# A change to a kernel

A Trainium2 kernel in Tile. Each change is traced through the code before it is run; then its result is given, and at the end why.

## The inputs

From the reference program:

~~~python
D_MODEL = 1024
BATCH = 1
SEQ = 512
DEPTH = 2
N_MIXERS = 2
N_S5_LAYERS = (DEPTH + 1) // 2
N_ATTN_LAYERS = DEPTH // 2
S5_GROUP = 16
S5_GROUPS = D_MODEL // S5_GROUP
S5_STATE = 64
S5_DT_MIN = 1e-3
S5_DT_MAX = 1e-1
S5_EIG_CLIP = -1e-4
ATTN_HEAD_DIM = 64
ATTN_HEADS = D_MODEL // (2 * ATTN_HEAD_DIM)
Q_BLOCK = 128
REL_BUCKETS = 32
REL_MAX_DIST = 128
D_FF = 2816
CONV_WIDTH = 3
NORM_EPS = 1e-6
SUBLN_EPS = 1e-5
kernel_name = "hybrid_s5_diffattn_convffn_encoder"
_drawn_inputs = setup_inputs
def setup_inputs(seed: int = 0) -> dict:
    key = jax.random.key(seed)
    ks = jax.random.split(key, 32)
    nA, nB = N_S5_LAYERS, N_ATTN_LAYERS
    G, P, C = S5_GROUPS, S5_STATE, S5_GROUP
    D, F, dh = D_MODEL, D_FF, ATTN_HEAD_DIM
    nrm = jax.random.normal
    f32 = jnp.float32
    lam_im_base = jnp.pi * jnp.arange(P, dtype=f32)
    return {
        "x": nrm(ks[0], (BATCH, SEQ, D), f32),
        "rel_bias": 0.5 * nrm(ks[1], (REL_BUCKETS, ATTN_HEADS), f32),
        "norm_mix_g": 1.0 + 0.02 * nrm(ks[2], (DEPTH, D), f32),
        "norm_ffn_g": 1.0 + 0.02 * nrm(ks[3], (DEPTH, D), f32),
        "final_norm_g": 1.0 + 0.02 * nrm(ks[4], (D,), f32),
        "s5_lambda_re": -0.5 + 0.01 * nrm(ks[5], (nA, 2, G, P), f32),
        "s5_lambda_im": lam_im_base + 0.01 * nrm(ks[6], (nA, 2, G, P), f32),
        "s5_log_step": jax.random.uniform(ks[7], (nA, 2, G), f32,
                                          minval=math.log(S5_DT_MIN), maxval=math.log(S5_DT_MAX)),
        "s5_b_re": nrm(ks[8], (nA, 2, G, P, C), f32) * (0.5 / C) ** 0.5,
        "s5_b_im": nrm(ks[9], (nA, 2, G, P, C), f32) * (0.5 / C) ** 0.5,
        "s5_c_re": nrm(ks[10], (nA, 2, G, C, P), f32) * (0.5 / P) ** 0.5,
        "s5_c_im": nrm(ks[11], (nA, 2, G, C, P), f32) * (0.5 / P) ** 0.5,
        "s5_d": nrm(ks[12], (nA, D), f32),
        "s5_glu_w": nrm(ks[13], (nA, D, D), f32) * D ** -0.5,
        "s5_glu_b": 0.01 * nrm(ks[14], (nA, D), f32),
        "attn_w_qkv": nrm(ks[15], (nB, D, 3 * D), f32) * D ** -0.5,
        "attn_lambda_q1": 0.1 * nrm(ks[16], (nB, dh), f32),
        "attn_lambda_k1": 0.1 * nrm(ks[17], (nB, dh), f32),
        "attn_lambda_q2": 0.1 * nrm(ks[18], (nB, dh), f32),
        "attn_lambda_k2": 0.1 * nrm(ks[19], (nB, dh), f32),
        "attn_subln_g": 1.0 + 0.02 * nrm(ks[20], (nB, 2 * dh), f32),
        "attn_w_o": nrm(ks[21], (nB, D, D), f32) * D ** -0.5,
        "ffn_w_up": nrm(ks[22], (DEPTH, D, 2 * F), f32) * D ** -0.5,
        "ffn_conv_w": nrm(ks[23], (DEPTH, CONV_WIDTH, 2 * F), f32) * CONV_WIDTH ** -0.5,
        "ffn_conv_b": 0.01 * nrm(ks[24], (DEPTH, 2 * F), f32),
        "ffn_w_down": nrm(ks[25], (DEPTH, F, D), f32) * F ** -0.5,
    }
def setup_inputs(seed=0):
    import zlib
    import numpy as np
    out = dict(_drawn_inputs(seed))
    spreads = {}
    factors = {'norm_ffn_g': 2.976,
     'final_norm_g': 24.284,
     's5_lambda_re': 200.0,
     's5_glu_b': 8.0,
     'attn_subln_g': 84.306,
     'ffn_conv_b': 4.931,
     's5_lambda_im': 24.32,
     's5_log_step': 25.515,
     's5_b_re': 33.728,
     's5_b_im': 33.56,
     's5_c_re': 33.704,
     's5_c_im': 33.4}
    for name, (base, spread) in spreads.items():
        noise = np.random.default_rng([zlib.crc32(name.encode()), seed]).standard_normal(out[name].shape)
        drawn = base * np.exp(spread * noise) if base else spread * noise
        out[name] = __import__('jax').numpy.asarray(drawn.astype(out[name].dtype))
    for name, factor in factors.items():
        out[name] = (out[name] * factor).astype(out[name].dtype)
    return out
~~~

## The kernel

This version passes the check below. Parts that the changes do not touch are left out, as marked.

~~~python
import math
from contextlib import ExitStack
import numpy as np
import concourse.bass as bass
import concourse.tile as tile
from concourse import mybir
from concourse._compat import with_exitstack
F32 = mybir.dt.float32
F32R = mybir.dt.float32r
I32 = mybir.dt.int32
AF = mybir.ActivationFunctionType
ALU = mybir.AluOpType
AX = mybir.AxisListType
PSUM = bass.MemoryType.PSUM
D = 1024
T = 512
NF = 22
LAMBDA_INIT = 0.8 - 0.6 * math.exp(-0.3 * 1)
# ... lines 19 to 27 left out
C_GLUB, C_MIX1, C_FFN0, C_FFN1, C_FIN, C_CW, C_CB, C_SUB = 0, 8, 16, 24, 32, 40, 304, 392
# ... lines 29 to 31 left out
def trunk(ctx, tc, xs, xt, sp, bx, cx, sv, vec, lamv, biasw, wglu, wup, wdn, wv, wqk, wo, out):
    nc = tc.nc
    V, S, G, PE, SY = nc.vector, nc.scalar, nc.gpsimd, nc.tensor, nc.sync
    def pool(name, bufs, side=None, space=None):
        kw = dict(name=name, bufs=bufs, reuse_waits="tile")
        if side:
            kw["side"] = side
        if space:
            kw["space"] = space
        return tc.alloc_tile_pool(**kw)
    ctx.enter_context(tc.manual_schedule())
    const = pool("const", 1, "left")
    hup = pool("hup", 1, "left")
    ap_ = pool("arena", 4, "left")
    def arena(dt, shape, name):
        return ap_.tile(shape, dt, tag="A", name=name)
    u = hup.tile([128, 64, 64], F32, tag="hu", name="u")
    s5c = pool("s5c", 1, "left")
    spt = s5c.tile([128, 3, 64], F32, name="spt")
    sct = s5c.tile([128, 192], F32, name="sct")
# ... lines 52 to 58 stand in the diff
    cpool = pool("cpool", 1, "right")
    cxt = cpool.tile([128, 2, 2048 + 16], F32, name="cxt")
    PR = cpool.tile([128, 8, 128], F32, name="PR")
    PI = cpool.tile([128, 8, 128], F32, name="PI")
    vs = pool("vs", 1, "right")
    bxt = arena(F32, [128, 2, 2048], "bxt")
    SY.dma_start(out=spt, in_=sp)
    SY.dma_start(out=svt, in_=sv)
    for i in range(4):
        SY.dma_start(out=u[:, 16 * i:16 * i + 16], in_=xs[:, 1024 * i:1024 * i + 1024])
# ... lines 69 to 75 stand in the diff
    bd = svt[:, 96:224]
    ident = svt[:, 224:352]
    ones = const.tile([128, 1], F32, name="ones")
    V.memset(ones, 1.0)
    units = [(wglu[i], 2048) for i in range(4)]
    def ffn_units(l):
        us = [(wup[l, j], 2048) for j in range(12)]
        us += [(wdn[l, m], 1408) for m in range(8)]
        us += [(wup[l, j], 2048) for j in range(12, 22)]
        us += [(wdn[l, 8 + m], 1408) for m in range(8)]
# ... lines 86 to 96 stand in the diff
            self.raw, self.hl, self.nd, self.ns, self.cur = {}, {}, 0, 0, -1
        def dma(self):
            i = self.nd
            if i < len(units):
                src, n = units[i]
                r = self.rawp.tile([128, 2048], F32, tag="raw", name=f"raw{i}")
                SY.dma_start(out=r[:, 0:n], in_=src)
                self.raw[i] = r
                self.nd += 1
        def split(self, half):
            i = self.ns
            if i >= len(units):
                return
            n = units[i][1]
            if half == 0:
                self.hl[i] = (
                    self.whl.tile([128, 2048], F32R, tag="hi", name=f"hi{i}"),
                    self.whl.tile([128, 2048], F32R, tag="lo", name=f"lo{i}"),
                )
            h0, h1 = (0, n // 256 * 128) if half == 0 else (n // 256 * 128, n)
            hi, lo = self.hl[i]
            S.activation(hi[:, h0:h1], self.raw[i][:, h0:h1], AF.Copy)
            V.tensor_tensor(lo[:, h0:h1], self.raw[i][:, h0:h1], hi[:, h0:h1].bitcast(F32), op=ALU.subtract)
            if half == 1:
                del self.raw[i]
                self.ns += 1
        def start(self):
            self.cur += 1
            while self.nd < min(self.cur + 3, len(units)):
                self.dma()
            return self.hl.pop(self.cur)
    ws = WStream()
    def rsqrt(dst, src, tmp, iters=3):
        V.tensor_scalar(dst.bitcast(I32), src.bitcast(I32), -0.5, 1597463007.0, op0=ALU.mult, op1=ALU.add)
        for _ in range(iters):
            V.tensor_tensor(tmp, dst, dst, op=ALU.mult)
            V.scalar_tensor_tensor(tmp, tmp, -0.5, src, op0=ALU.mult, op1=ALU.mult)
            V.scalar_tensor_tensor(dst, tmp, 1.5, dst, op0=ALU.add, op1=ALU.mult)
    def chains(*gens):
        live = list(gens)
# ... lines 137 to 143 left out
    sq = arena(F32, [128, 4096], "sq")
    tsc = arena(F32, [128, 4096], "tsc")
# ... lines 146 to 153 left out
    for i in range(4):
        S.activation(sq[:, 1024 * i:1024 * i + 1024], uf[:, 1024 * i:1024 * i + 1024], AF.Square)
    for i in range(8):
        PE.matmul(ssp, lhsT=bd, rhs=sq[:, 512 * i:512 * i + 512], start=(i == 0), stop=(i == 7))
    def gain(g0, g1):
        for gi in range(g0, g1):
            S.activation(u[:, gi], u[:, gi], AF.Copy, scale=gnu[:, gi:gi + 1])
    lre, lim, lst = spt[:, 0], spt[:, 1], spt[:, 2]
    def vexp(dst, z):
# ... lines 163 to 165 left out
        V.tensor_scalar(n, z, LOG2E, MAGIC, op0=ALU.mult, op1=ALU.add)
        yield
        V.tensor_scalar(n, n, MAGIC, None, op0=ALU.subtract)
        yield
        V.scalar_tensor_tensor(r, n, -LN2_HI, z, op0=ALU.mult, op1=ALU.add)
        yield
        V.scalar_tensor_tensor(r, n, -LN2_LO, r, op0=ALU.mult, op1=ALU.add)
        yield
        V.tensor_scalar(p, r, EXP_C[7], None, op0=ALU.mult)
        yield
        for k in range(6, 0, -1):
            V.scalar_tensor_tensor(p, p, EXP_C[k], r, op0=ALU.add, op1=ALU.mult)
            yield
        V.tensor_scalar(r.bitcast(I32), n, 127.0, 8388608.0, op0=ALU.add, op1=ALU.mult)
        yield
        V.scalar_tensor_tensor(dst, p, 1.0, r, op0=ALU.add, op1=ALU.mult)
        yield
    step, mag, ang, nn, rr, sh, cs, sn, zz = (tmp() for _ in range(9))
    nr, den, q1, q2, q3, q4 = (tmp() for _ in range(6))
    def ch_den():
        V.tensor_scalar(lre, lre, -1e-4, None, op0=ALU.min)
        yield
        V.tensor_tensor(q1, lre, lre, op=ALU.mult)
        yield
        V.tensor_tensor(q2, lim, lim, op=ALU.mult)
        yield
        V.tensor_tensor(den, q1, q2, op=ALU.add)
# ... lines 193 to 195 left out
    def ch_ang():
        V.tensor_tensor(ang, step, lim, op=ALU.mult)
        yield
        V.tensor_scalar(nn, ang, 1.0 / (2 * math.pi), MAGIC, op0=ALU.mult, op1=ALU.add)
        yield
        V.tensor_scalar(nn, nn, MAGIC, None, op0=ALU.subtract)
        yield
        V.scalar_tensor_tensor(rr, nn, -TWO_PI_1, ang, op0=ALU.mult, op1=ALU.add)
        yield
        V.scalar_tensor_tensor(rr, nn, -TWO_PI_2, rr, op0=ALU.mult, op1=ALU.add)
        yield
        V.scalar_tensor_tensor(rr, nn, -TWO_PI_3, rr, op0=ALU.mult, op1=ALU.add)
        yield
        V.tensor_scalar(rr, rr, PI_CLAMP, -PI_CLAMP, op0=ALU.min, op1=ALU.max)
        S.activation(sh, rr, AF.Sin, scale=0.5)
        S.activation(sn, rr, AF.Sin)
# ... lines 212 to 215 left out
        V.tensor_tensor(cs, sh, sh, op=ALU.mult)
        yield
        V.tensor_scalar(cs, cs, -2.0, 1.0, op0=ALU.mult, op1=ALU.add)
        yield
    def ch_mag():
        V.tensor_tensor(zz, step, lre, op=ALU.mult)
# ... lines 222 to 233 left out
    def cmul(orr, oi, ar, ai, br, bi, n, alt=0):
# ... lines 235 to 237 left out
        V.tensor_tensor(v[0], ar, br, op=ALU.mult)
        yield
        V.tensor_tensor(v[1], ai, bi, op=ALU.mult)
        yield
        V.tensor_tensor(v[2], ar, bi, op=ALU.mult)
        yield
        V.tensor_tensor(v[3], ai, br, op=ALU.mult)
        yield
        V.tensor_tensor(orr, v[0], v[1], op=ALU.subtract)
        yield
        V.tensor_tensor(oi, v[2], v[3], op=ALU.add)
        yield
    def pk(k, n=1):
        if n == 1:
            return PRh[:, k], PIh[:, k]
        return [x[:, k:k + 1].to_broadcast([128, n, 64]) for x in (PRh, PIh)]
    def ch_f():
        V.tensor_scalar(nr, PRh[:, 1], -1.0, None, op0=ALU.add)
# ... lines 256 to 258 left out
        V.tensor_tensor(q1, nr, lre, op=ALU.mult)
# ... lines 260 to 262 left out
        V.tensor_tensor(q2, nr, lim, op=ALU.mult)
        yield
        V.tensor_tensor(q1, q1, q3, op=ALU.add)
        yield
        V.tensor_tensor(q4, q4, q2, op=ALU.subtract)
# ... lines 268 to 280 left out
    def ftab(g4):
        f = F[g4] = ps1.tile([128, 2, 2, 8, 16], F32, tag="F", name="F", bufs=2)
        for dr in range(2):
            for ti, tab in enumerate((FRh, FIh)):
                src = tab[64 * dr:64 * dr + 64, :, g4 * 16:g4 * 16 + 16]
                if dr == 0:
                    src = src[:, ::-1]
                for ri in range(2):
                    dst = f[64 * ri:64 * ri + 64, dr, ti]
                    sg = 1.0 if ri + ti == 0 else -1.0
                    if g4 == 0 and dr == 1:
                        V.tensor_scalar(dst, src, sg, None, op0=ALU.mult)
                    else:
                        S.mul(dst, src, sg)
# ... lines 295 to 298 left out
    def tok():
        ss, ms, rt = tmp(), tmp(), tmp()
        V.tensor_reduce(ss, ssp.rearrange("p (g j) -> p j g", j=64), axis=AX.X, op=ALU.add)
        V.tensor_scalar(ms, ss, 1.0 / D, 1e-6, op0=ALU.mult, op1=ALU.add)
        rsqrt(rst, ms, rt)
    def unorm(c):
        ub = u[:, 8 * c:8 * c + 8]
        G.tensor_tensor(ub, ub, rst.unsqueeze(1).to_broadcast([128, 8, 64]), op=ALU.mult)
    ddg = vs.tile([128, 16, 16], F32, name="ddg")
    G.tensor_tensor(
        ddg, dq.unsqueeze(2).to_broadcast([128, 16, 16]), dmask.unsqueeze(1).to_broadcast([128, 16, 16]), op=ALU.mult
# ... lines 310 to 314 left out
    def bc(x, d0):
        return x[:, d0:d0 + 8].unsqueeze(2).to_broadcast([128, 8, 8, 16])
    def kbc(tab):
        return tab.rearrange("p k d -> p d k").unsqueeze(3).to_broadcast([128, 8, 8, 16])
# ... lines 319 to 322 left out
    def wbuild():
        for b4 in range(4):
            wt = arena(F32, [128, 2, 16, 8, 16], f"W{b4}")
            W.append(wt)
            for hf in range(2):
                for dr in range(2):
                    d0 = dr * 64 + (2 * b4 + hf) * 8
                    dst = wt[:, dr, hf * 8:hf * 8 + 8]
# ... lines 331 to 334 left out
                    G.tensor_tensor(dst, bc(X1, d0), kbc(a1), op=ALU.mult)
                    G.tensor_tensor(w2, bc(X2, d0), kbc(a2), op=ALU.mult)
                    G.tensor_tensor(dst, dst, w2, op=ALU.add)
                    yield
    wgen = wbuild()
    def in_mm(b, vts):
        p2, dr = divmod(b, 2)
        ips = ps1.tile([128, 4, 2, 64], F32, tag="ips", name="ips", bufs=1)
        for pl in range(4):
            for e in range(2):
                i = 2 * pl + e
                for ri in range(2):
                    PE.matmul(
# ... lines 348 to 353 left out
        S.copy(IZ[:, :, dr, :, p2 * 4:p2 * 4 + 4], ips.rearrange("p r i j -> p j i r"))
    def kt(p2, kq):
        ktp = ps1.tile([128, 2, 2, 128], F32, tag="k", name="ktp", bufs=2)
        for dr in range(2):
            for q in range(2):
                PE.transpose(ktp[:, dr, q], kq[:, dr, q], ident)
        for dr, kk in ((0, KF), (1, KB)):
            S.copy(
# ... lines 362 to 366 left out
    for b in range(18):
        p2, dr = divmod(b, 2)
        if b < 16:
            d0 = dr * 64 + p2 * 8
            f = F[p2 // 2]
            fl = (p2 % 2) * 8
            vb = vs.tile([128, 8, 8, 16], F32, tag="vb", name="vb", bufs=3)
            vb2 = ps1.tile([128, 8, 8, 16], F32, tag="vb2", name="vb2", bufs=1)
            V.tensor_tensor(vb, bc(Xb, d0), kbc(f[:, dr, 0, :, fl:fl + 8]), op=ALU.mult)
            V.tensor_tensor(vb2, bc(Yb, d0), kbc(f[:, dr, 1, :, fl:fl + 8]), op=ALU.mult)
            V.tensor_tensor(vb, vb, vb2, op=ALU.add)
            vtt[b] = []
        for q in range(2):
            if b < 16:
                vtp = ps1.tile([128, 4, 128], F32, tag="vtp", name="vtp", bufs=1)
                for i in range(4):
                    PE.transpose(vtp[:, i], vb[:, q * 4 + i].rearrange("p k c -> p (k c)"), ident)
                vt = vs.tile([128, 4, 128], F32, tag="vt", name="vt", bufs=4)
                S.copy(vt, vtp)
                vtt[b].append(vt)
            if q == 0 and 0 < b < 16:
                in_mm(b - 1, vtt.pop(b - 1))
        if b == 15:
            in_mm(15, vtt.pop(15))
        if b < 16:
            if dr == 0:
                kps = ps1.tile([128, 2, 2, 128], F32, tag="k", name="kps", bufs=2)
            for q in range(2):
                for i in range(4):
                    dg = d0 + q * 4 + i
                    PE.matmul(
# ... lines 398 to 404 left out
            if dr == 1:
                kq = vs.tile([128, 2, 2, 128], F32, tag="kq", name="kq", bufs=2)
                S.copy(kq, kps)
# ... lines 408 to 415 left out
            for _ in range(4):
                next(fgen, None)
        if b % 2 == 0 and b >= 2:
            kq = kqs[b // 2 - 1]
            V.tensor_tensor(kq[:, 0, :, 112:128], kq[:, 0, :, 112:128], kq[:, 1, :, 0:16], op=ALU.add)
            V.tensor_tensor(kq[:, 0, :, 112:128], kq[:, 0, :, 112:128], ddg[:, b - 2:b], op=ALU.add)
        if b % 2 == 1 and b >= 3:
            kt(b // 2 - 1, kqs.pop(b // 2 - 1))
        if b == 1:
            chains(cmul(*pk(3), *pk(1), *pk(2), 1), cmul(*pk(5), *pk(1), *pk(4), 1, alt=1))
            chains(cmul(PRh[:, 6:9], PIh[:, 6:9], PRh[:, 2:5], PIh[:, 2:5], *pk(4, 3), 3))
            for dr in range(2):
                for ri in range(2):
                    for tab, src in ((PR, PRh), (PI, PIh)):
                        G.tensor_scalar(tab[64 * ri:64 * ri + 64, :, 64 * dr:64 * dr + 64], src[64 * dr:64 * dr + 64, 1:9],
                                        -1.0 if tab is PI and ri == 0 else 1.0, None, op0=ALU.mult)
            for e in range(2):
                for dr in range(2):
                    rows = slice(64 * dr, 64 * dr + 64)
                    av, iv = (x[rows, 8].rearrange("p (r e) -> p r e", e=2)[:, :, e] for x in (PRh, PIh))
                    for c0, src, sg in ((32 * dr, av, 1.0), (64 + 64 * dr, iv, 1.0), (96 + 64 * dr, iv, -1.0)):
                        G.tensor_scalar(sct[64 * e:64 * e + 64, c0:c0 + 32], src, sg, None, op0=ALU.mult)
    for _ in wgen:
# ... lines 439 to 443 left out
    for t in range(8):
        SY.dma_start(out=TT[0:16 * (t + 1), t], in_=KF[16 * (7 - t):128])
        if t < 7:
            SY.dma_start(out=TT[16 * (t + 1):128, t], in_=KB[16:16 * (8 - t)])
# ... lines 448 to 450 left out
    S.copy(scp[:, 0:192], sct)
# ... lines 452 to 454 left out
    def intra(bk):
        yp = ps2.tile([128, 4, 8, 16], F32, tag="yp", name="yp", bufs=5)
        yb[bk] = yp
        for pl in range(4):
            for e in range(2):
                gi = (bk * 4 + pl) * 2 + e
                PE.matmul(yp[64 * e:64 * e + 64, pl], lhsT=u[:, gi], rhs=TT[:, :, gi], start=(pl == 0), stop=False,
# ... lines 462 to 464 left out
    for bk in range(NB, 8):
        intra(bk)
        S.copy(ys[bk - NB], yb.pop(bk))
# ... lines 468 to 472 left out
    def out_half(bk, half, dr):
        yp = yb[bk]
        j0 = 32 * half
        for pl in range(4):
            pr = bk * 4 + pl
            for e in range(2):
                gl = (pr % 8) * 2 + e
                r0 = 64 * e + j0
                PE.matmul(yp[r0:r0 + 32, pl], lhsT=IZ[:, j0:j0 + 32, dr, e, pr], rhs=W[pr // 8][:, dr, gl],
                          start=False, stop=True, skip_group_check=True, tile_position=(0, r0))
    for s in range(64):
        sl = s % 8
        cur = St[:, sl]
        if s < 63:
# ... lines 487 to 492 left out
            for dr in range(2):
                V.tensor_tensor(acc[dr], cur[:, dr], ARt[:, dr].unsqueeze(1).to_broadcast([128, 2, 32]), op=ALU.mult)
                V.tensor_tensor(scr0[:, dr], cur[:, dr, ::-1], AIt[:, dr], op=ALU.mult)
            for dr in range(2):
                V.tensor_tensor(acc[dr], acc[dr], scr0[:, dr], op=ALU.add)
            for dr in range(2):
                j = s if dr == 0 else 63 - s
                V.tensor_tensor(nx[:, dr], acc[dr], IZ[:, j, dr], op=ALU.add)
        if sl == 7:
            b8 = s - 7
            for dr in range(2):
                for e in range(2):
                    for ri in range(2):
                        src = St[64 * e:64 * e + 64, :, dr, ri]
                        if dr == 0:
                            dst = IZ[64 * ri:64 * ri + 64, b8:b8 + 8, dr, e]
                        else:
                            dst = IZ[64 * ri:64 * ri + 64, 56 - b8:64 - b8, dr, e]
                            src = src[:, ::-1]
                        S.copy(dst, src)
# ... lines 513 to 518 left out
    ws.rawp = pool("raw", 2, "right")
    ws.whl = pool("whl", 2, "right")
    ws.dma()
    ws.dma()
# ... lines 523 to 528 left out
    def out_fin(bk):
        if bk >= NB:
            yb[bk] = ps2.tile([128, 4, 8, 16], F32, tag="yp", name="yp", bufs=5)
            for pl in range(4):
                pr = bk * 4 + pl
                for dr in range(2):
                    for e in range(2):
                        PE.matmul(yb[bk][64 * e:64 * e + 64, pl], lhsT=IZ[:, :, dr, e, pr],
# ... lines 537 to 545 left out
        src = yb.pop(bk).rearrange("p r t c -> p t r c")
        if bk >= NB:
            V.tensor_tensor(dst, src, ys[bk - NB].rearrange("p r t c -> p t r c"), op=ALU.add)
        elif bk % 2 == 0:
            S.copy(dst, src)
        else:
            V.tensor_copy(dst, src)
    def gelu(blk):
        Y = Yt.pop(blk)
        if blk % 2 == 0:
            gx[blk // 2] = arena(F32R, [128, 4, 2, 512], f"gx{blk}")
        for e in range(2):
            tr = ps2.tile([128, 64, 8], F32, tag="yp", name="tr", bufs=5)
            for t in range(8):
                PE.transpose(tr[:, :, t], Y[64 * e:64 * e + 64, t].rearrange("p r c -> p (r c)"),
                             ident[64 * e:64 * e + 64, 64 * e:64 * e + 64])
            gt = syp.tile([128, 512], F32, tag="yy", name="gt")
            S.activation(gt, tr.rearrange("p j t -> p (j t)"), AF.Gelu_apprx_tanh)
            ghi, glo = ghl(e * 4 + blk)
            S.activation(ghi, gt, AF.Copy)
            V.tensor_tensor(glo, gt, ghi.bitcast(F32), op=ALU.subtract)
    for blk in range(4):
# ... lines 568 to 571 left out
        if blk == 1:
            ws.split(0)
            ws.split(1)
    gelu(3)
    h = hup.tile([128, 8, 512], F32, tag="hu", name="h")
    for i in range(2):
        SY.dma_start(out=h[:, 4 * i:4 * i + 4], in_=xt[:, 2048 * i:2048 * i + 2048].rearrange("p (m t) -> p m t", t=512))
# ... lines 579 to 584 left out
    xhi = xnp.tile([128, 8, 512], F32R, name="xhi")
    xlo = xnp.tile([128, 8, 512], F32R, name="xlo")
    psd = [None]
    def mm3(ps, wh, wl, xh, xl, first, last):
        PE.matmul(ps, lhsT=wh, rhs=xh, start=first, stop=False)
        PE.matmul(ps, lhsT=wh, rhs=xl, start=False, stop=False)
        PE.matmul(ps, lhsT=wl, rhs=xh, start=False, stop=last)
    ssum = [None]
    def norm_part(m, gcol, first, split=True):
        sqt = wk.tile([128, 512], F32, tag="sqt", name="sqt", bufs=1)
        S.activation(sqt, h[:, m], AF.Square)
        if first:
            ssum[0] = wk.tile([128, 512], F32, tag="ssum", name="ssum", bufs=1)
            G.tensor_copy(ssum[0], sqt)
        else:
            G.tensor_tensor(ssum[0], ssum[0], sqt, op=ALU.add)
        if split:
# ... lines 602 to 623 stand in the diff
    for un in range(4):
        wh, wl = ws.start()
        for ml in range(2):
            m = 2 * un + ml
            ws.split(ml)
            ps = psd[0].tile([128, 512], F32, tag="mm", name="ps", bufs=6)
            for ki, k in enumerate(korder):
                ghi, glo = ghl(k)
                o = (ml * 8 + k) * 128
                mm3(ps, wh[:, o:o + 128], wl[:, o:o + 128], ghi, glo, ki == 0, ki == 7)
            th = gl.tile([128, 512], F32, tag="th", name="th", bufs=2)
            S.activation(th, ps, AF.Tanh, bias=hb[:, m:m + 1], scale=0.5)
            ghi, glo = ghl(m)
            gs = gl.tile([128, 512], F32, tag="gs", name="gs", bufs=2)
            G.tensor_tensor(gs, ghi.bitcast(F32), glo.bitcast(F32), op=ALU.add)
            V.scalar_tensor_tensor(th, th, 1.0, gs, op0=ALU.add, op1=ALU.mult)
            V.scalar_tensor_tensor(h[:, m], th, 0.5, h[:, m], op0=ALU.mult, op1=ALU.add)
            norm_part(m, C_FFN0, m == 0)
    if DBG:
        SY.dma_start(out=DBG["h1"], in_=h.rearrange("p m t -> p (m t)"))
    gl.release()
    def ffn(l, next_gcol, split_next, hook):
        fp = pool(f"ffn{l}", 1, "left")
        tpb = [fp.tile([128, 514], F32, name=f"tpb{i}") for i in range(4)]
        for t in tpb:
            G.memset(t[:, 0:514:513], 0.0)
        _, rb = None, None
        acts = {}
        state = {"rb": None, "slot": None, "nt": 0}
# ... lines 653 to 666 stand in the diff
                cw = [vect[:, C_CW + (l * 3 + i) * 44 + c:C_CW + (l * 3 + i) * 44 + c + 1] for i in range(3)]
                cb = vect[:, C_CB + l * 44 + c:C_CB + l * 44 + c + 1]
                V.tensor_tensor(tb[:, 1:513], ps, state["rb"], op=ALU.mult)
                acc = fp.tile([128, 512], F32, tag="acc", name="acc", bufs=4)
                S.activation(acc, tb[:, 1:513], AF.Identity, bias=cb, scale=cw[1])
# ... lines 672 to 677 stand in the diff
            S.activation(accs[0], accs[0], AF.Silu)
            V.tensor_tensor(accs[0], accs[0], accs[1], op=ALU.mult)
            S.activation(sl[:, j % 4, 0], accs[0], AF.Copy)
            V.tensor_tensor(sl[:, j % 4, 1], accs[0], sl[:, j % 4, 0].bitcast(F32), op=ALU.subtract)
            acts[j] = (sl[:, j % 4, 0], sl[:, j % 4, 1])
        def down(hf):
            for m in range(8):
                wh, wl = ws.start()
                ws.split(0)
                ws.split(1)
                ps = psd[0].tile([128, 512], F32, tag="mm", name="ps", bufs=6)
                for k in range(11):
                    ah, al = acts[hf * 11 + k]
                    mm3(ps, wh[:, k * 128:k * 128 + 128], wl[:, k * 128:k * 128 + 128], ah, al, k == 0, k == 10)
                V.tensor_tensor(h[:, m], ps, h[:, m], op=ALU.add)
                if hf == 1:
                    norm_part(m, next_gcol, m == 0, split_next)
        for j in range(12):
            up(j)
        down(0)
        for j in range(12, 22):
            up(j)
        down(1)
        fp.release()
    ffn(0, C_MIX1, True, None)
    psd[0].release()
    if DBG:
# ... lines 705 to 725 stand in the diff
            ws.split(1)
            for kl in range(2):
                k = un * 2 + kl
                for q in range(4):
                    xh, xl = xhi[:, k, 128 * q:128 * q + 128], xlo[:, k, 128 * q:128 * q + 128]
                    wk_h, wk_l = wh[:, kl * 512:kl * 512 + 512], wl[:, kl * 512:kl * 512 + 512]
# ... lines 732 to 741 stand in the diff
            V.scalar_tensor_tensor(lo, vps[q], rtk[:, q:q + 1], hi.bitcast(F32), op0=ALU.mult, op1=ALU.subtract)
    qk = {}
    def proj(hd, which):
        st = {}
        def part(k0):
# ... lines 747 to 757 stand in the diff
                        k == 0, k == 7)
                if k0 == 6:
                    tq = at.tile([128, 512], F32, tag="tq", name="tq", bufs=1)
                    V.scalar_tensor_tensor(tq, st["ps"], 0.125 if which == 0 else 1.0, rbt, op0=ALU.mult, op1=ALU.mult)
                    t = qk[hd]
                    S.activation(t[:, 2 * which], tq, AF.Copy)
                    V.tensor_tensor(t[:, 2 * which + 1], tq, t[:, 2 * which].bitcast(F32), op=ALU.subtract)
# ... lines 765 to 876 stand in the diff
    psd[0].release()
    psd[0] = pool("ps5", 1, space=PSUM)
    ffn(1, C_FIN, False, None)
# ... lines 880 to 886 stand in the diff
        (SY if m % 2 == 0 else S).dma_start(out=out[:, 512 * m:512 * m + 512], in_=y)
    psd[0].release()
    fin.release()
    wk.release()
    xnp.release()
    ws.whl.release()
    ws.rawp.release()
    ap_.release()
    hup.release()
    const.release()
def _buckets():
    rel = np.arange(-511, 512)
    n = np.abs(rel)
    nf = np.maximum(n, 1).astype(np.float32)
    large = 8 + (np.log(nf / np.float32(8)) / np.float32(math.log(128 / 8)) * np.float32(8)).astype(np.int32)
    large = np.minimum(large, 15)
    return np.where(rel > 0, 16, 0) + np.where(n < 8, n, large)
def _layout(i):
# ... lines 905 to 908 left out
    r["xs"] = f(x.reshape(64, 8, 2, 32, 16).transpose(1, 4, 3, 2, 0).reshape(128, 4096))
    r["xt"] = f(x.T.reshape(8, 128, 512).transpose(1, 0, 2).reshape(128, 4096))
    def dgp(v):
        return v.reshape(2, 2, 32, 64).transpose(0, 3, 2, 1).reshape(128, 64)
    ls = np.broadcast_to(a["s5_log_step"][0][:, :, None], (2, 64, 64))
    r["sp"] = f(np.stack([dgp(a["s5_lambda_re"][0]), dgp(a["s5_lambda_im"][0]), dgp(ls)], 1))
    def bl(v):
        return v.reshape(2, 2, 32, 64, 16).transpose(3, 0, 2, 1, 4).reshape(64, 2048)
    def cl(v):
        return v.reshape(2, 2, 32, 16, 64).transpose(4, 0, 2, 1, 3).reshape(64, 2048)
# ... lines 919 to 926 left out
    gn = a["norm_mix_g"][0].reshape(2, 32, 16).transpose(2, 1, 0).reshape(16, 64)
    sv[:, 0:64] = np.tile(gn, (8, 1))
    dd = a["s5_d"][0].reshape(2, 16, 2, 16)
    dqv = np.zeros((2, 2, 32, 16), np.float32)
    dqv[:, :, :16, :] = dd.transpose(2, 0, 3, 1)
    sv[:, 64:80] = dqv.reshape(128, 16)
# ... lines 933 to 937 left out
    def cols(v):
        return v.reshape(-1, 128).T
# ... lines 940 to 942 left out
    vec[:, C_FFN1:C_FFN1 + 8] = cols(a["norm_ffn_g"][1])
    vec[:, C_FIN:C_FIN + 8] = cols(a["final_norm_g"])
    vec[:, C_CW:C_CW + 264] = cols(a["ffn_conv_w"])
    vec[:, C_CB:C_CB + 88] = cols(a["ffn_conv_b"])
    vec[:, C_SUB] = a["attn_subln_g"][0]
    r["vec"] = vec
    lam = np.stack([a["attn_lambda_q1"][0], a["attn_lambda_k1"][0], a["attn_lambda_q2"][0], a["attn_lambda_k2"][0]])
    r["lamv"] = f(np.broadcast_to(lam[None], (128, 4, 64)))
    tbl = a["rel_bias"][_buckets()]
    idx = np.clip(np.arange(896)[None] - 384 - np.arange(128)[:, None] + 511, 0, 1022)
    r["biasw"] = f(tbl[idx].transpose(2, 0, 1))
    w = a["s5_glu_w"][0].reshape(8, 128, 4, 2, 128)
    r["wglu"] = f(w.transpose(2, 1, 3, 0, 4).reshape(4, 128, 2048))
    w = a["ffn_w_up"].reshape(2, 8, 128, 2, NF, 128)
    r["wup"] = f(w.transpose(0, 4, 2, 3, 1, 5).reshape(2, NF, 128, 2048))
    w = a["ffn_w_down"].reshape(2, 2, 11, 128, 8, 128)
    r["wdn"] = f(w.transpose(0, 1, 4, 3, 2, 5).reshape(2, 16, 128, 1408))
    qkv = a["attn_w_qkv"][0]
    w = qkv[:, 2048:].reshape(4, 2, 128, 2, 512)
# ... lines 962 to 969 stand in the diff
    import concourse.bacc as _bacc
    from concourse.bass_utils import run_bass_kernel_spmd as _run
    arrays = _layout(inputs)
    nc = _bacc.Bacc("TRN2", target_bir_lowering=False, num_devices=1)
    args = [nc.dram_tensor(n, arrays[n].shape, F32, kind="ExternalInput").ap() for n in _ORDER]
    o = nc.dram_tensor("out", (128, 4096), F32, kind="ExternalOutput").ap()
    with tile.TileContext(nc) as tc:
        trunk(tc, *args, o)
    r = _run(nc, [arrays], core_ids=[0])
    y = np.asarray(r.results[0]["out"])
    return np.ascontiguousarray(y.reshape(128, 8, 512).transpose(2, 1, 0).reshape(1, T, D))
~~~

## The check

Each version is built for the chip and then run in the instruction-level simulator with its race detector on. The run must end, and the outputs must be finite and agree with the reference within bounds. A version can fail by a data race, a semaphore race, a deadlock, NaN or inf, wrong values, a read of memory that it has not written, or a refusal by the build. The simulator fills memory that was never written with NaN and refuses most reads of bytes that still belong to an earlier tile. Tile gives a tile its slot at its first write; tiles of one tag take their slots in the order in which the code first writes them, while other ready work may be reordered; a deadlock over slots is found when the kernel is built.

## Change 1, to the kernel above

~~~diff
--- before.py
+++ after.py
@@ -52,7 +52,6 @@
     scr0 = s5c.tile([128, 2, 2, 32], F32, name="scr0")
     svt = const.tile([128, 64 + 16 + 16 + 128 + 128], F32, name="svt")
     vect = const.tile([128, NVEC], F32, name="vect")
-    lamt = const.tile([128, 4, 64], F32, name="lamt")
     izp = pool("iz", 1, "left")
     IZ = izp.tile([128, 64, 2, 2, 32], F32, name="IZ")
     syp = pool("syp", 4, "left")
@@ -69,7 +68,6 @@
     SY.dma_start(out=bxt, in_=bx)
     SY.dma_start(out=cxt, in_=cx)
     SY.dma_start(out=vect, in_=vec)
-    SY.dma_start(out=lamt, in_=lamv)
     gnu = svt[:, 0:64]
     dq = svt[:, 64:80]
     dmask = svt[:, 80:96]
@@ -86,11 +84,8 @@
         return us
     units += ffn_units(0)
     units += [(wv[i], 1024) for i in range(8)]
-    for h in range(8):
-        units += [(wqk[h, 0], 1024), (wqk[h, 1], 1024)]
-        if h in (6, 7):
-            units += [(wo[h - 6], 1024)]
-    units += [(wo[2 + i], 1024) for i in range(6)]
+    units += [(wqk[h // 2, h % 2], 1024) for h in range(16)]
+    units += [(wo[i], 2048) for i in range(4)]
     units += ffn_units(1)
     class WStream:
         def __init__(self):
@@ -602,22 +597,37 @@
             gc = vect[:, gcol + m:gcol + m + 1]
             S.activation(xhi[:, m], h[:, m], AF.Copy, scale=gc)
             V.scalar_tensor_tensor(xlo[:, m], h[:, m], gc, xhi[:, m].bitcast(F32), op0=ALU.mult, op1=ALU.subtract)
-    def tok_rstd(src, n, eps):
+    def rstd_stat(src, n, eps):
         st = psd[0].tile([128, 512], F32, tag="aux", name="st", bufs=1)
         for q in range(4):
             PE.matmul(st[:, q:q + 1], lhsT=src[:, 128 * q:128 * q + 128], rhs=ones, start=True, stop=True)
         t3 = wk.tile([128, 3, 4], F32, tag="t3", name="t3", bufs=2)
         V.tensor_scalar(t3[:, 0], st[:, 0:4], 1.0 / n, eps, op0=ALU.mult, op1=ALU.add)
         rsqrt(t3[:, 1], t3[:, 0], t3[:, 2])
+        return t3[:, 1]
+    def rstd_bcast(rt, n):
         rp = psd[0].tile([128, 512], F32, tag="aux", name="rp", bufs=1)
         for q in range(4):
-            PE.matmul(rp[:, 128 * q:128 * q + 128], lhsT=t3[:, 1, q:q + 1].to_broadcast([128, 128]), rhs=ident,
+            PE.matmul(rp[:, 128 * q:128 * q + 128], lhsT=rt[:, q:q + 1].to_broadcast([128, 128]), rhs=ident,
                       start=True, stop=True)
         rb = wk.tile([128, 512], F32, tag=f"rb{n}", name="rb", bufs=1)
         S.copy(rb, rp)
-        return t3[:, 1], rb
+        return rb
     psd[0] = pool("ps3", 1, space=PSUM)
     gl = pool("glu", 1, "left")
+    lamt = gl.tile([128, 4, 64], F32, name="lamt")
+    S.dma_start(out=lamt, in_=lamv)
+    lt = gl.tile([128, 2, 64], F32, name="lt")
+    lsum = gl.tile([128, 4], F32, name="lsum")
+    for i in range(2):
+        V.tensor_tensor(lt[:, i], lamt[:, 2 * i], lamt[:, 2 * i + 1], op=ALU.mult)
+        V.tensor_reduce(lsum[:, i:i + 1], lt[:, i], axis=AX.X, op=ALU.add)
+    S.activation(lsum[:, 2:4], lsum[:, 0:2], AF.Exp)
+    nlam = const.tile([128, 1], F32, name="nlam")
+    V.tensor_tensor(nlam, lsum[:, 3:4], lsum[:, 2:3], op=ALU.subtract)
+    V.tensor_scalar(nlam, nlam, -LAMBDA_INIT, None, op0=ALU.add)
+    gsub = const.tile([128, 1], F32, name="gsub")
+    V.tensor_scalar(gsub, vect[:, C_SUB:C_SUB + 1], 1.0 - LAMBDA_INIT, None, op0=ALU.mult)
     hb = gl.tile([128, 8], F32, name="hb")
     V.tensor_scalar(hb, vect[:, C_GLUB:C_GLUB + 8], 0.5, None, op0=ALU.mult)
     korder = [0, 4, 1, 5, 2, 6, 3, 7]
@@ -653,14 +663,7 @@
         def up(j):
             wh, wl = ws.start()
             accs = []
-            for gv in range(2):
-                ws.split(gv)
-                ps = psd[0].tile([128, 512], F32, tag="mm", name="ps", bufs=6)
-                for k in range(8):
-                    o = (gv * 8 + k) * 128
-                    mm3(ps, wh[:, o:o + 128], wl[:, o:o + 128], xhi[:, k], xlo[:, k], k == 0, k == 7)
-                    if j == 0 and gv == 0 and k == 7:
-                        _, state["rb"] = tok_rstd(ssum[0], D, 1e-6)
+            def evac(gv, ps):
                 tb = tpb[state["nt"] % 4]
                 state["nt"] += 1
                 c = gv * NF + j
@@ -672,6 +675,22 @@
                 V.scalar_tensor_tensor(acc, tb[:, 0:512], cw[0], acc, op0=ALU.mult, op1=ALU.add)
                 V.scalar_tensor_tensor(acc, tb[:, 2:514], cw[2], acc, op0=ALU.mult, op1=ALU.add)
                 accs.append(acc)
+            for gv in range(2):
+                ws.split(gv)
+                ps = psd[0].tile([128, 512], F32, tag="mm", name="ps", bufs=6)
+                for k in range(8):
+                    o = (gv * 8 + k) * 128
+                    mm3(ps, wh[:, o:o + 128], wl[:, o:o + 128], xhi[:, k], xlo[:, k], k == 0, k == 7)
+                    if j == 0 and gv == 1 and k == 0:
+                        rt = rstd_stat(ssum[0], D, 1e-6)
+                    if j == 0 and gv == 1 and k == 6:
+                        state["rb"] = rstd_bcast(rt, D)
+                if j == 0 and gv == 0:
+                    ps0 = ps
+                    continue
+                if j == 0:
+                    evac(0, ps0)
+                evac(gv, ps)
             if j % 4 == 0:
                 state["slot"] = arena(F32R, [128, 4, 2, 512], f"act{l}_{j}")
             sl = state["slot"]
@@ -705,21 +724,11 @@
         SY.dma_start(out=DBG["h2"], in_=h.rearrange("p m t -> p (m t)"))
     at = pool("attn", 1, "left")
     psd[0] = pool("ps4", 1, space=PSUM)
-    lt = const.tile([128, 2, 64], F32, name="lt")
-    lsum = const.tile([128, 4], F32, name="lsum")
-    for i in range(2):
-        V.tensor_tensor(lt[:, i], lamt[:, 2 * i], lamt[:, 2 * i + 1], op=ALU.mult)
-        V.tensor_reduce(lsum[:, i:i + 1], lt[:, i], axis=AX.X, op=ALU.add)
-    S.activation(lsum[:, 2:4], lsum[:, 0:2], AF.Exp)
-    nlam = const.tile([128, 1], F32, name="nlam")
-    V.tensor_tensor(nlam, lsum[:, 3:4], lsum[:, 2:3], op=ALU.subtract)
-    V.tensor_scalar(nlam, nlam, -LAMBDA_INIT, None, op0=ALU.add)
-    gsub = const.tile([128, 1], F32, name="gsub")
-    V.tensor_scalar(gsub, vect[:, C_SUB:C_SUB + 1], 1.0 - LAMBDA_INIT, None, op0=ALU.mult)
+    def bank(tag, name):
+        return psd[0].tile([128, 512], F32, tag=tag, name=name, bufs={"sc": 2, "tr": 2, "pj": 2, "pv": 1, "aux": 1}[tag])
     vsl = [arena(F32R, [128, 4, 2, 512], f"v{i}") for i in range(2)]
-    rtok = rbt = None
     for eh in range(2):
-        vps = [psd[0].tile([128, 512], F32, tag="mm", name="ps", bufs=6) for _ in range(4)]
+        vps = [bank(t, "vps") for t in (("sc", "sc", "tr", "tr"), ("pj", "pj", "pv", "sc"))[eh]]
         for un in range(4):
             wh, wl = ws.start()
             ws.split(0)
@@ -732,10 +741,12 @@
                     PE.matmul(vps[q], lhsT=xh, rhs=wk_h, start=(k == 0), stop=False)
                     PE.matmul(vps[q], lhsT=xh, rhs=wk_l, start=False, stop=False)
                     PE.matmul(vps[q], lhsT=xl, rhs=wk_h, start=False, stop=(k == 7))
-            if eh == 0 and un == 0:
-                rtok, rbt = tok_rstd(ssum[0], D, 1e-6)
+            if eh == 0 and un == 1:
+                rtok = rstd_stat(ssum[0], D, 1e-6)
                 rtk = const.tile([128, 4], F32, name="rtk")
                 V.tensor_copy(rtk, rtok)
+            if eh == 0 and un == 2:
+                rbt = rstd_bcast(rtk, D)
         for q in range(4):
             hi, lo = vsl[eh][:, q, 0], vsl[eh][:, q, 1]
             S.activation(hi, vps[q], AF.Copy, scale=rtk[:, q:q + 1])
@@ -747,11 +758,11 @@
             def f():
                 if k0 == 0:
                     st["w"] = ws.start()
-                    ws.split(0)
-                    ws.split(1)
-                    st["ps"] = psd[0].tile([128, 512], F32, tag="mm", name="ps", bufs=6)
+                    st["ps"] = bank("pj", "pj")
                     if which == 0:
                         qk[hd] = at.tile([128, 4, 512], F32R, tag="qk", name="qkt", bufs=2)
+                if k0 < 4:
+                    ws.split(k0 // 2)
                 wh, wl = st["w"]
                 for k in range(k0, k0 + 2):
                     mm3(st["ps"], wh[:, k * 128:k * 128 + 128], wl[:, k * 128:k * 128 + 128], xhi[:, k], xlo[:, k],
@@ -765,112 +776,159 @@
             return f
         return [part(k0) for k0 in (0, 2, 4, 6)]
     ot = {}
-    def oproj(hf, un):
-        st = {}
-        def part(ml):
-            def f():
-                if ml == 0:
-                    st["w"] = ws.start()
-                    ws.split(0)
-                    ws.split(1)
-                m = un * 2 + ml
-                wh, wl = st["w"]
-                ps = psd[0].tile([128, 512], F32, tag="mm", name="ps", bufs=6)
-                for k in range(4):
-                    o = (ml * 4 + k) * 128
-                    mm3(ps, wh[:, o:o + 128], wl[:, o:o + 128], ot[hf][:, k, 0], ot[hf][:, k, 1], k == 0, k == 3)
-                V.tensor_tensor(h[:, m], ps, h[:, m], op=ALU.add)
-                if hf == 1:
-                    norm_part(m, C_FFN1, m == 0)
-            return f
-        return [part(0), part(1)]
-    def scores(hd, q, bias):
+    wop = {}
+    def owt(hf, m):
+        un = 2 * hf + m // 4
+        if un not in wop:
+            wop[un] = ws.start()
+            if un < 3:
+                ws.split(0)
+                ws.split(1)
+        return wop[un]
+    def osum(hf, m, ps, ks):
+        wh, wl = owt(hf, m)
+        for k in ks:
+            o = ((m % 4) * 4 + k) * 128
+            mm3(ps, wh[:, o:o + 128], wl[:, o:o + 128], ot[hf][:, k, 0], ot[hf][:, k, 1], k == 0, k == 3)
+    def oadd(hf, m, ps, first=False):
+        V.tensor_tensor(h[:, m], ps, h[:, m], op=ALU.add)
+        if hf == 1:
+            norm_part(m, C_FFN1, first)
+    def ofull(hf, m):
+        def f():
+            ps = bank("pj", "po")
+            osum(hf, m, ps, range(4))
+            oadd(hf, m, ps)
+        return f
+    sc, mxs, pds, biases = {}, {}, {}, {}
+    def load_bias(hd):
+        biases[hd] = at.tile([128, 896], F32, tag="bias", name="bias", bufs=2)
+        SY.dma_start(out=biases[hd], in_=biasw[hd])
+    def scores(i):
+        hd, q = divmod(i, 4)
         t = qk[hd]
-        sc = []
-        mx = at.tile([128, 8], F32, tag="mx", name="mx", bufs=4)
+        mx = mxs[i] = at.tile([128, 8], F32, tag="mx", name="mx", bufs=4)
+        pss = [bank("sc", "sc") for _ in range(2)]
+        for n, (a, b) in enumerate(((0, 2), (0, 3), (1, 2))):
+            for c in range(2):
+                r = slice(64 * c, 64 * c + 64)
+                PE.matmul(pss[c], lhsT=t[r, a, 128 * q:128 * q + 128], rhs=t[r, b], start=(n == 0), stop=(n == 2))
+        sc[i] = []
         for c in range(2):
-            r = slice(64 * c, 64 * c + 64)
-            ps = psd[0].tile([128, 512], F32, tag="mm", name="ps", bufs=6)
-            qh, ql = t[r, 0, 128 * q:128 * q + 128], t[r, 1, 128 * q:128 * q + 128]
-            PE.matmul(ps, lhsT=qh, rhs=t[r, 2], start=True, stop=False)
-            PE.matmul(ps, lhsT=qh, rhs=t[r, 3], start=False, stop=False)
-            PE.matmul(ps, lhsT=ql, rhs=t[r, 2], start=False, stop=True)
-            s = at.tile([128, 512], F32, tag="s", name="s", bufs=4)
-            V.tensor_tensor_reduce(s, ps, bias[:, 384 - 128 * q:896 - 128 * q], op0=ALU.add, op1=ALU.max, scale=1.0,
-                                   scalar=-3.0e38, accum_out=mx[:, c:c + 1])
-            sc.append(s)
+            s = at.tile([128, 512], F32, tag=f"s{c}", name="s", bufs=3 - c)
+            V.tensor_tensor_reduce(s, pss[c], biases[hd][:, 384 - 128 * q:896 - 128 * q], op0=ALU.add, op1=ALU.max,
+                                   scale=1.0, scalar=-3.0e38, accum_out=mx[:, c:c + 1])
+            sc[i].append(s)
         V.tensor_scalar(mx[:, 2:4], mx[:, 0:2], -1.0, None, op0=ALU.mult)
         for c in range(2):
-            S.activation(sc[c], sc[c], AF.Exp, bias=mx[:, 2 + c:3 + c], accum_out=mx[:, 4 + c:5 + c])
+            S.activation(sc[i][c], sc[i][c], AF.Exp, bias=mx[:, 2 + c:3 + c], accum_out=mx[:, 4 + c:5 + c])
+    def norm1(i):
+        mx = mxs[i]
         V.reciprocal(mx[:, 6:8], mx[:, 4:6])
         V.tensor_tensor(mx[:, 7:8], mx[:, 7:8], nlam, op=ALU.mult)
-        G.tensor_scalar(sc[1], sc[1], mx[:, 7:8], None, op0=ALU.mult)
-        pd = at.tile([128, 512], F32, tag="pd", name="pd", bufs=2)
-        V.scalar_tensor_tensor(pd, sc[0], mx[:, 6:7], sc[1], op0=ALU.mult, op1=ALU.add)
-        return pd
-    def transp(pd, q, pt):
-        ps = psd[0].tile([128, 4, 128], F32, tag="mm", name="ptp", bufs=6)
+        G.tensor_scalar(sc[i][1], sc[i][1], mx[:, 7:8], None, op0=ALU.mult)
+    def norm2(i):
+        s0, s1 = sc.pop(i)
+        V.scalar_tensor_tensor(s0, s0, mxs.pop(i)[:, 6:7], s1, op0=ALU.mult, op1=ALU.add)
+        pds[i] = s0
+    ptt = arena(F32R, [128, 4, 2, 512], "pt")
+    def transp(i):
+        pd = pds.pop(i)
+        q = i % 4
+        ps = bank("tr", "ptp").rearrange("p (k t) -> p k t", t=128)
         for kt in range(4):
             PE.transpose(ps[:, kt], pd[:, 128 * kt:128 * kt + 128], ident)
-        hi, lo = pt[:, :, 0, 128 * q:128 * q + 128], pt[:, :, 1, 128 * q:128 * q + 128]
+        hi, lo = ptt[:, :, 0, 128 * q:128 * q + 128], ptt[:, :, 1, 128 * q:128 * q + 128]
         S.activation(hi, ps, AF.Copy)
-        V.tensor_tensor(lo, ps, hi.bitcast(F32), op=ALU.subtract)
-    def pv(hd, pt):
-        ps = psd[0].tile([128, 512], F32, tag="pv", name="pvp", bufs=1)
+        return lambda: V.tensor_tensor(lo, ps, hi.bitcast(F32), op=ALU.subtract)
+    pvs = {}
+    def pv(hd):
+        ps = bank("pv", "pvp")
         for kt in range(4):
             c0 = 128 * (hd % 4)
             vh, vl = (vsl[hd // 4][:, kt, i, c0:c0 + 128] for i in range(2))
-            mm3(ps, vh, vl, pt[:, kt, 0], pt[:, kt, 1], kt == 0, kt == 3)
+            mm3(ps, vh, vl, ptt[:, kt, 0], ptt[:, kt, 1], kt == 0, kt == 3)
         sqt = wk.tile([128, 512], F32, tag="sqt", name="sqt", bufs=1)
         S.activation(sqt, ps, AF.Square)
-        return ps, sqt
-    def subln(hd, ps, sqt):
-        _, rb = tok_rstd(sqt, 128, 1e-5)
+        pvs[hd] = (ps, sqt)
+    def sub1(hd):
+        pvs[hd] += (rstd_stat(pvs[hd][1], 128, 1e-5),)
+    def sub2(hd):
+        ps, _, rt = pvs.pop(hd)
+        rb = rstd_bcast(rt, 128)
         tq = at.tile([128, 512], F32, tag="tq", name="tq", bufs=1)
         V.scalar_tensor_tensor(tq, ps, gsub, rb, op0=ALU.mult, op1=ALU.mult)
+        if hd % 4 == 0:
+            ot[hd // 4] = arena(F32R, [128, 4, 2, 512], f"o{hd}")
         o = ot[hd // 4]
         S.activation(o[:, hd % 4, 0], tq, AF.Copy)
         V.tensor_tensor(o[:, hd % 4, 1], tq, o[:, hd % 4, 0].bitcast(F32), op=ALU.subtract)
+    load_bias(0)
+    load_bias(1)
     for f in proj(0, 0) + proj(0, 1):
         f()
-    for hd in range(8):
-        fill = []
-        if hd < 7:
-            fill += proj(hd + 1, 0) + proj(hd + 1, 1)
-        if hd in (5, 6):
-            fill += oproj(0, hd - 5)
-        if hd == 7:
-            fill += oproj(0, 2) + oproj(0, 3)
-        fill = fill[::-1]
-        def fl(n=1):
-            for _ in range(n):
-                if fill:
-                    fill.pop()()
-        bias = at.tile([128, 896], F32, tag="bias", name="bias", bufs=1)
-        S.dma_start(out=bias, in_=biasw[hd])
-        if hd % 4 == 0:
-            ot[hd // 4] = arena(F32R, [128, 4, 2, 512], f"o{hd}")
-        pt = arena(F32R, [128, 4, 2, 512], f"pt{hd}")
-        pds = [None] * 4
-        pds[0] = scores(hd, 0, bias)
-        fl(2)
-        pds[1] = scores(hd, 1, bias)
-        fl(2)
-        transp(pds[0], 0, pt)
-        pds[2] = scores(hd, 2, bias)
-        fl(2)
-        transp(pds[1], 1, pt)
-        pds[3] = scores(hd, 3, bias)
-        fl(2)
-        transp(pds[2], 2, pt)
-        fl(1)
-        transp(pds[3], 3, pt)
-        fl(10)
-        ps, sqt = pv(hd, pt)
-        subln(hd, ps, sqt)
-    for un in range(4):
-        for f in oproj(1, un):
-            f()
+    fill = []
+    for hd in range(1, 8):
+        fill += proj(hd, 0) + proj(hd, 1)
+    fill += [ofull(0, m) for m in range(8)]
+    fill = fill[::-1]
+    def fl(n=1):
+        for _ in range(n):
+            if fill:
+                fill.pop()()
+    fl(2)
+    for i in range(32):
+        hd, q = divmod(i, 4)
+        if q == 0 and 0 < hd < 7:
+            load_bias(hd + 1)
+        scores(i)
+        if i >= 6 and i % 4 == 2:
+            pv((i - 6) // 4)
+        lo = transp(i - 2) if i >= 2 else None
+        if i >= 1:
+            norm1(i - 1)
+        if lo:
+            lo()
+        fl()
+        if i >= 1:
+            norm2(i - 1)
+        if i >= 6 and i % 4 == 3:
+            sub1((i - 7) // 4)
+        fl()
+        if i >= 8 and i % 4 == 0:
+            sub2((i - 8) // 4)
+    sub2(6)
+    lo = transp(30)
+    norm1(31)
+    lo()
+    norm2(31)
+    fl(8)
+    pp = {}
+    for m in range(2):
+        pp[m] = bank("sc", "po")
+        osum(1, m, pp[m], range(3))
+    lo = transp(31)
+    lo()
+    for m in range(2, 4):
+        pp[m] = bank("pj", "po")
+        osum(1, m, pp[m], range(3))
+    pv(7)
+    m = 4
+    pp[m] = bank("tr", "po")
+    osum(1, m, pp[m], range(3))
+    sub1(7)
+    m = 5
+    pp[m] = bank("tr", "po")
+    osum(1, m, pp[m], range(3))
+    sub2(7)
+    for n, m in enumerate(range(8)):
+        if m not in pp:
+            pp[m] = bank("pj", "po")
+            osum(1, m, pp[m], range(3))
+        osum(1, m, pp[m], [3])
+        oadd(1, m, pp[m], n == 0)
+        if m in (3, 4):
+            ws.split(m - 3)
     if DBG:
         SY.dma_start(out=DBG["h3"], in_=h.rearrange("p m t -> p (m t)"))
     at.release()
@@ -880,7 +938,7 @@
     if DBG:
         SY.dma_start(out=DBG["h4"], in_=h.rearrange("p m t -> p (m t)"))
     fin = pool("fin", 1, "left")
-    _, rb = tok_rstd(ssum[0], D, 1e-6)
+    rb = rstd_bcast(rstd_stat(ssum[0], D, 1e-6), D)
     for m in range(8):
         y = fin.tile([128, 512], F32, tag="y", name="y", bufs=4)
         V.scalar_tensor_tensor(y, h[:, m], vect[:, C_FIN + m:C_FIN + m + 1], rb, op0=ALU.mult, op1=ALU.mult)
@@ -962,8 +1020,8 @@
     r["wv"] = f(w.transpose(3, 0, 2, 1, 4).reshape(8, 128, 1024))
     w = qkv[:, :2048].reshape(8, 128, 2, 8, 128)
     r["wqk"] = f(w.transpose(3, 2, 1, 0, 4).reshape(8, 2, 128, 1024))
-    w = a["attn_w_o"][0].reshape(2, 4, 128, 4, 2, 128)
-    r["wo"] = f(w.transpose(0, 3, 2, 4, 1, 5).reshape(8, 128, 1024))
+    w = a["attn_w_o"][0].reshape(2, 4, 128, 2, 4, 128)
+    r["wo"] = f(w.transpose(0, 3, 2, 4, 1, 5).reshape(4, 128, 2048))
     return r
 _ORDER = ["xs", "xt", "sp", "bx", "cx", "sv", "vec", "lamv", "biasw", "wglu", "wup", "wdn", "wv", "wqk", "wo"]
 def kernel(**inputs):
~~~

### Trace

1. Hunks, in the diff's order.
- `lamt` leaves `const`, and its SY load goes.
- `units`: 16 `wqk` units of 1024, then 4 `wo` units of 2048.
- `tok_rstd` becomes `rstd_stat` and `rstd_bcast`; tags `aux`, `t3`, `rb{n}`.
- The lambda arithmetic moves into pool `gl`; `nlam` and `gsub` stay in `const`.
- `up(j)`: `evac`, with block 0 delayed at j=0 (tag `mm`).
- `bank` gives sc 2, tr 2, pj 2, pv 1, aux 1; `vps` uses them.
- `proj` spreads its splits over k0=0 and 2.
- New `owt`/`osum`/`oadd`/`ofull`, two-step `norm1`/`norm2`, one `ptt`, tags `s0` (3) and `s1` (2), bias 2, a pipelined loop of 32 and a hand-written tail.
- Final norm call; host layout of `wo`.

2. Lambda block. `lamt` is written by `S.dma_start(out=lamt, in_=lamv)` before the first `V.tensor_tensor(lt[:, i], ...)`, and Tile supplies the DMA wait. `nlam` = exp(second) - exp(first) - LAMBDA_INIT, as before. `gl.release()` frees only `lamt`, `lt`, `lsum` and `hb` together with the GLU tiles, and attention reads only `nlam` and `gsub`. `vect` is loaded near the start.

3. Space. `const` loses 1024+512+16 = 1552 bytes before padding and `gl` gains the same. In `at`, the old s 4×2048 + pd 2×2048 + bias 3584 = 15872; the new s 5×2048 + bias 2×3584 = 17408. That is +1536 in `at` against -1552 in `const`, so attention does not grow. PSUM in ps4: 2+2+2+1+1 = 8 banks, exactly the eight available.

4. Units against consumers. `wqk[h // 2, h % 2]` gives (0,0),(0,1),(1,0)..., the order in which `proj(hd, 0) + proj(hd, 1)` starts them. `wo` follows, and `fill` puts `ofull` after proj(7,1). Layout: the reshape (2,4,128,2,4,128) has axes hf,k,p,mh,ml,c; the transpose gives hf,mh,p,ml,k,c. Unit 2hf+mh holds column (ml*4+k)*128, which equals `((m % 4) * 4 + k) * 128` with `un = 2 * hf + m // 4`. The values match.

5. `up(0)`. At gv=0 the matmuls fill ps0, then `continue`. At gv=1, k=0 runs `rstd_stat`; k=6 sets `state["rb"]`; after k=7 come `evac(0, ps0)` and `evac(1, ps)`. Is `rb` read before it is set? No: both evacs follow. The open group in `mm` and the `aux` matmuls use different banks, so the `start=True` ones clear no bits of ps; PSUM Partial Sum Buffer in the Trainium skill limits that clear to the output's own bank and quadrants. Two of six `mm` slots are held.

6. V projection. eh=0 holds sc, sc, tr, tr; eh=1 takes pj, pj, pv and a third `sc`, which reuses vps[0] of eh=0. The evacuation loop of eh=0 precedes it in code. `rtk` is copied at un=1, before `rstd_bcast(rtk, D)` at un=2 and before the first scale by `rtk`. `ssum` is not rewritten until the tail.

7. Fill timing. There are 56 proj parts plus 8 `ofull`, 64 in all; pops are 2 + 64. Before `scores(4*hd)`, 2+8hd parts are popped against 8hd needed. At hd=1, 10 against 8; at hd=7, 58 against 56. qk[hd+1] is first written at part 8hd+3, the second pop of i=4hd, and takes the slot of qk[hd-1], last read by scores(4hd-1). No cycle. The `ofull` parts 56..63 run at i=27..30; ot[0] is finished by `sub2(3)` at i=20.

8. Score slots. s0(i) is written at i and read by transp(i) at i+2, after scores(i+2): three live, three slots. s1(i) is last read by norm2(i) at i+1, and scores(i+2) reuses it: two suffice. Bias hd+1 loads at i=4hd into the slot of bias hd-1, last read at 4hd-1. Loads 0 and 1 come first and 2..7 follow, so all eight exist.

9. Could the interleaved c=0 and c=1 score matmuls collide? They are different row tiles, which may not access the same bank at the same time, but `pss = [bank("sc", "sc") for _ in range(2)]` gives each its own live bank. Both `sc` tiles are read by `tensor_tensor_reduce` before the next scores.

10. The single `ptt`. pv(0) runs at i=6; transp(3) ran at i=5; transp(4), the first overwrite, comes after pv(0) in i=6. The same holds at hd=6: transp(27) at i=29, pv(6) at i=30, then transp(28). In the tail 30, 31, then pv(7). Each deferred `lo()` is called before another `tr` tile is taken. Tile adds the write-after-read waits on the same tile.

11. pv, aux, sqt. pv(hd) at 4hd+6, sub1 at 4hd+7, sub2 at 4hd+8, next pv at 4hd+10. sub2(6) is called after the loop, before pv(7). `sqt` (1 slot) is also used by `norm_part`, but `ofull(0, m)` has hf=0, so none intervenes; the tail's norm_part calls follow sub1(7). t3[:, 1] lives from sub1 to sub2 with no other t3 between.

12. Arena, 4 slots: v0, v1, pt, o0, then o4 at i=24. v0 serves heads 0..3 and was last read by pv(3) at i=18, so o4 can take it. In `ffn(1)` act1_0, _4 and _8 can take v1, pt and o0, all finished.

13. Weight slots (hi/lo 2, raw 2). Each start is followed by splitting the next unit into the slot of the previous one. wo0's start splits wo1 over the last wqk, finished at part 55; wo2's start splits wo3 over wo1, finished by `ofull(0,7)` at i=30. Suspicion: in the tail wo3 starts at m=4 while wo2 is still needed for k=3 of m=0..3. `if un < 3:` suppresses the split there, and `if m in (3, 4): ws.split(m - 3)` splits the first FFN unit only after m=3's last read of wo2. Both halves exist before `up(0)` pops them. The raw load issued at wo3's start reuses raw of wo3, already split. No cycle.

14. Tail banks. pp0,1 in sc, pp2,3 in pj, pp4,5 in tr; each open group has its own bank. m=6 takes pp2's `pj` slot after `oadd` of m=2, and m=7 takes pp3's after m=3. osum over range(3) needs heads 4..6, ready after sub2(6); k=3 follows sub2(7). First is n==0, so `ssum` starts afresh. `xhi` is overwritten only after proj(7) has read it.

15. Weighing. No certain or schedule-dependent fault appears. The riskiest access is the split of the first FFN unit into wo2's hi/lo slot in the tail, closed by `if un < 3:` together with `if m in (3, 4):`. The single `ptt` is next, closed by pv preceding transp in the loop. The forecast is a pass; the residual risk lies in slot or space details of the builder.

Verdict before the run: it passes the check (chance of passing: 87 in 100).

### Result

The version passed the check.

## Why change 1 passed

A near version deadlocked:

~~~text
DeadlockException: Deadlock detected!
Tile hi72_7274 (needed by I-7276, InstActivation from kernel.py::113) is waiting for a slot of tag 'hi' of pool 'whl' (bufs=2); all of that tag's slots are held by hi70_7136, hi71_7239.
Tile raw74_7315 (needed by I-7316, InstDMACopy from kernel.py::98) is waiting for a slot of tag 'raw' of pool 'raw' (bufs=2); all of that tag's slots are held by raw72_7237, raw73_7272.
If the tiles on a line above must be live at the same time, raise bufs= for their tag or give some of them another tag.
  line 1031, in kernel: with tile.TileContext(nc) as tc:
~~~

From that version to this one:

~~~diff
--- before.py
+++ after.py
@@ -86,5 +86,5 @@
     units += [(wv[i], 1024) for i in range(8)]
     units += [(wqk[h // 2, h % 2], 1024) for h in range(16)]
-    units += [(wo[i], 1024) for i in range(8)]
+    units += [(wo[i], 2048) for i in range(4)]
     units += ffn_units(1)
     class WStream:
@@ -779,14 +779,15 @@
     wop = {}
     def owt(hf, m):
-        un = 4 * hf + m // 2
+        un = 2 * hf + m // 4
         if un not in wop:
             wop[un] = ws.start()
-            ws.split(0)
-            ws.split(1)
+            if un < 3:
+                ws.split(0)
+                ws.split(1)
         return wop[un]
     def osum(hf, m, ps, ks):
         wh, wl = owt(hf, m)
         for k in ks:
-            o = ((m % 2) * 4 + k) * 128
+            o = ((m % 4) * 4 + k) * 128
             mm3(ps, wh[:, o:o + 128], wl[:, o:o + 128], ot[hf][:, k, 0], ot[hf][:, k, 1], k == 0, k == 3)
     def oadd(hf, m, ps, first=False):
@@ -927,4 +928,6 @@
         osum(1, m, pp[m], [3])
         oadd(1, m, pp[m], n == 0)
+        if m in (3, 4):
+            ws.split(m - 3)
     if DBG:
         SY.dma_start(out=DBG["h3"], in_=h.rearrange("p m t -> p (m t)"))
@@ -1018,6 +1021,6 @@
     w = qkv[:, :2048].reshape(8, 128, 2, 8, 128)
     r["wqk"] = f(w.transpose(3, 2, 1, 0, 4).reshape(8, 2, 128, 1024))
-    w = a["attn_w_o"][0].reshape(2, 4, 128, 4, 2, 128)
-    r["wo"] = f(w.transpose(0, 3, 2, 4, 1, 5).reshape(8, 128, 1024))
+    w = a["attn_w_o"][0].reshape(2, 4, 128, 2, 4, 128)
+    r["wo"] = f(w.transpose(0, 3, 2, 4, 1, 5).reshape(4, 128, 2048))
     return r
 _ORDER = ["xs", "xt", "sp", "bx", "cx", "sv", "vec", "lamv", "biasw", "wglu", "wup", "wdn", "wv", "wqk", "wo"]
~~~

The risk lies in the tail: the k=3 products wait for `sub2(7)`, so first passes over `range(3)` leave every weight unit they start still needed. `whl` has two `hi` slots.

By recount, `wo` begins at unit 66 (4 + 38 + 8 + 16). In the near version eight 1024-wide units are 66 to 73, so the tail's m=0, 2 and 4 start 70, 71 and 72. Starting 71 at m=2 also splits 72, which needs the slot of 70. That slot waits for `osum(1, m, pp[m], [3])` of m=0 and 1. Those need head 7's output, and the last ScalarE calls that make it, in `pv(7)` and `sub2(7)`, come later in code than the split on the same in-order queue. This matches the message: `hi72` waits while `hi70` and `hi71` hold the slots. `raw74` waits behind it, because `raw72` is not split yet. The message names the slots; the queue part of the cycle is likely, read from the code.

Here the four 2048-wide units are 66 to 69 and the tail needs only 68 and 69, exactly two slots. `if un < 3:` keeps 70 from being split when 69 starts. `if m in (3, 4):` splits it after m=3, the last read of 68, and before `up(0)` pops it.

The trace in hindsight. The forecast was right. Step 13 decided it: it asked about the wo2 slot and closed it with `if un < 3:` and the late `ws.split(m - 3)`. Recounted and holding: 64 parts with `ofull` at i=27 to 30, 2+8hd pops against 8hd, three `s0` and two `s1` slots, +1536 against -1552 bytes, eight PSUM banks. Step 13 left unsaid why an earlier split would hang, namely that it would sit on S ahead of the head-7 work its slot depends on. The pass settles step 15's doubt about builder slots and space, and the single `ptt` in the checker. A run on a chip: not run.

To carry over. When a Tile change defers the last products of several outputs until a late operand, count the streamed weight units still needed against the slots of their tag. Check that no prefetch split for a further unit is issued before the last read of the unit whose slot it takes.
